# Attention probability-value product moved to split float32r operands, with single-buffered V and KV tiles and reordered projection jobs

A Trainium2 kernel in raw Bass, reviewed for correctness before it was run.

## The reference

~~~python
import jax, jax.numpy as jnp
from jax import lax
import numpy as np
D_MODEL = 1024
BATCH = 1
SEQ = 1024
DEPTH = 1
DEC_BATCH = 8
DEC_SEQ = 1
PAST_LEN = 2048
PAGE_SIZE = 128
N_HEADS = 16
HEAD_DIM = 64
N_KV_HEADS = 4
GROUP = N_HEADS // N_KV_HEADS
ATTN_WIDTH = N_HEADS * HEAD_DIM
KV_WIDTH = N_KV_HEADS * HEAD_DIM
WINDOW = 128
ATTN_BLOCK = WINDOW
ATTN_SCALE = HEAD_DIM ** -0.5
NEG_BIG = -1e30
SGU_CHUNK = 128
SGU_WIDTH = D_MODEL
SGU_GROUPS = 8
SGU_GROUP_DIM = SGU_WIDTH // SGU_GROUPS
D_FF = 4 * D_MODEL
EPS = 1e-6
IN_SIZES = (SGU_WIDTH, SGU_WIDTH, ATTN_WIDTH, KV_WIDTH, KV_WIDTH, D_MODEL, D_MODEL)
IN_WIDTH = sum(IN_SIZES)
IN_OFFSETS = tuple(int(o) for o in np.cumsum(IN_SIZES)[:-1])
kernel_name = "hybrid_gated_sgu_swa_decoder_step"
def rmsnorm(x, g):
    xf = x.astype(jnp.float32)
    y = xf * lax.rsqrt(jnp.mean(xf * xf, axis=-1, keepdims=True) + EPS)
    return (y * g.astype(jnp.float32)).astype(x.dtype)
def alibi_slopes():
    h = jnp.arange(1, N_HEADS + 1, dtype=jnp.float32)
    return jnp.exp2(-8.0 * h / N_HEADS)
def in_proj(x, ln1_g, w_in):
    xn = rmsnorm(x, ln1_g)
    h = xn @ w_in
    u, v, q, k, va, ga, gb = jnp.split(h, IN_OFFSETS, axis=-1)
    u = jax.nn.gelu(u)
    v = jax.nn.gelu(v)
    lead = x.shape[:-1]
    q = q.reshape(lead + (N_KV_HEADS, GROUP, HEAD_DIM))
    k = k.reshape(lead + (N_KV_HEADS, HEAD_DIM))
    va = va.reshape(lead + (N_KV_HEADS, HEAD_DIM))
    return u, v, q, k, va, ga, gb
def sink_attend(q, k, v, dist, valid, sinks, slopes):
    s = jnp.einsum('...qhgd,...shd->...hgqs', q, k).astype(jnp.float32) * ATTN_SCALE
    s = s - slopes.reshape(N_KV_HEADS, GROUP, 1, 1) * dist.astype(jnp.float32)
    s = jnp.where(valid, s, NEG_BIG)
    sink = jnp.broadcast_to(sinks.astype(jnp.float32).reshape(N_KV_HEADS, GROUP, 1, 1), s.shape[:-1] + (1,))
    p = jax.nn.softmax(jnp.concatenate([s, sink], axis=-1), axis=-1)[..., :-1]
    return jnp.einsum('...hgqs,...shd->...qhgd', p.astype(v.dtype), v)
def swa_prompt(q, k, v, sinks, slopes):
    B, T = q.shape[0], q.shape[1]
    nb = T // ATTN_BLOCK
    qb = q.reshape(B, nb, ATTN_BLOCK, N_KV_HEADS, GROUP, HEAD_DIM)
    kb = k.reshape(B, nb, ATTN_BLOCK, N_KV_HEADS, HEAD_DIM)
    vb = v.reshape(B, nb, ATTN_BLOCK, N_KV_HEADS, HEAD_DIM)
    prev = lambda a: jnp.concatenate([jnp.zeros_like(a[:, :1]), a[:, :-1]], axis=1)
    kband = jnp.concatenate([prev(kb), kb], axis=2)
    vband = jnp.concatenate([prev(vb), vb], axis=2)
    qi = jnp.arange(ATTN_BLOCK)[:, None] + ATTN_BLOCK
    kj = jnp.arange(2 * ATTN_BLOCK)[None, :]
    diff = qi - kj
    blk = jnp.arange(nb)[:, None, None]
    key_ok = (blk * ATTN_BLOCK + kj[None] - ATTN_BLOCK) >= 0
    valid = (((diff >= 0) & (diff <= WINDOW))[None] & key_ok)[:, None, None]
    o = sink_attend(qb, kband, vband, diff, valid, sinks, slopes)
    w = min(WINDOW, T)
    return o.reshape(B, T, ATTN_WIDTH), k[:, T - w:], v[:, T - w:]
def swa_sample(q, k, v, cache_k, cache_v, sinks, slopes):
    T = q.shape[1]
    w_buf = cache_k.shape[1]
    kf = jnp.concatenate([cache_k, k], axis=1)
    vf = jnp.concatenate([cache_v, v], axis=1)
    diff = (jnp.arange(T)[:, None] + w_buf) - jnp.arange(w_buf + T)[None, :]
    valid = (diff >= 0) & (diff <= WINDOW)
    o = sink_attend(q, kf, vf, diff, valid, sinks, slopes)
    return o.reshape(q.shape[0], T, ATTN_WIDTH), kf[:, T:], vf[:, T:]
def causal_mix_matrix(sgu_w):
    mask = jnp.tril(jnp.ones((SGU_CHUNK, SGU_CHUNK), dtype=bool))
    return sgu_w * mask.astype(sgu_w.dtype)
def sgu_prompt(u, v, g, sgu_w, sgu_b):
    B, T, _ = v.shape
    nc = T // SGU_CHUNK
    vn = rmsnorm(v, g).reshape(B, nc, SGU_CHUNK, SGU_GROUPS, SGU_GROUP_DIM)
    mixed = jnp.einsum('gts,bcsgd->bctgd', causal_mix_matrix(sgu_w), vn) + sgu_b.T[None, None, :, :, None]
    return u * mixed.reshape(B, T, SGU_WIDTH)
def sgu_sample(u, v, g, sgu_w, sgu_b):
    Bd, T, _ = v.shape
    vn = rmsnorm(v, g)
    vg = vn.reshape(Bd, T, SGU_GROUPS, SGU_GROUP_DIM)
    w = causal_mix_matrix(sgu_w)[:, :T, :T]
    mixed = jnp.einsum('gts,bsgd->btgd', w, vg) + sgu_b[:, :T].T[None, :, :, None]
    return u * mixed.reshape(Bd, T, SGU_WIDTH), vn
def merge_and_ffn(x, a, b, ga, gb, w_oa, w_ob, w_out, ln2_g, w_up, w_down):
    h = jax.nn.sigmoid(ga) * (a @ w_oa) + jax.nn.sigmoid(gb) * (b @ w_ob)
    x = x + h @ w_out
    xn = rmsnorm(x, ln2_g)
    return x + jnp.square(jax.nn.relu(xn @ w_up)) @ w_down
def setup_inputs(seed: int = 0) -> dict:
    key = jax.random.key(seed)
    ks = jax.random.split(key, 20)
    nrm = lambda k, shape, scale: jax.random.normal(k, shape, jnp.float32) * scale
    gain = lambda k, shape: 1.0 + nrm(k, shape, 0.02)
    cache_shape = (DEPTH, DEC_BATCH, WINDOW, N_KV_HEADS, HEAD_DIM)
    return {
        "x_prompt": nrm(ks[0], (BATCH, SEQ, D_MODEL), 1.0),
        "x_sample": nrm(ks[1], (DEC_BATCH, DEC_SEQ, D_MODEL), 1.0),
        "cache_k_win": nrm(ks[2], cache_shape, 1.0),
        "cache_v_win": nrm(ks[3], cache_shape, 1.0),
        "ln1_g": gain(ks[4], (DEPTH, D_MODEL)),
        "w_in": nrm(ks[5], (DEPTH, D_MODEL, IN_WIDTH), D_MODEL ** -0.5),
        "sgu_norm_g": gain(ks[6], (DEPTH, SGU_WIDTH)),
        "sgu_w": nrm(ks[7], (DEPTH, SGU_GROUPS, SGU_CHUNK, SGU_CHUNK), 0.5 * SGU_CHUNK ** -0.5),
        "sgu_b": 1.0 + nrm(ks[8], (DEPTH, SGU_GROUPS, SGU_CHUNK), 0.1),
        "attn_sinks": nrm(ks[9], (DEPTH, N_HEADS), 1.0),
        "w_oa": nrm(ks[10], (DEPTH, SGU_WIDTH, D_MODEL), SGU_WIDTH ** -0.5),
        "w_ob": nrm(ks[11], (DEPTH, ATTN_WIDTH, D_MODEL), ATTN_WIDTH ** -0.5),
        "w_out": nrm(ks[12], (DEPTH, D_MODEL, D_MODEL), D_MODEL ** -0.5),
        "ln2_g": gain(ks[13], (DEPTH, D_MODEL)),
        "w_up": nrm(ks[14], (DEPTH, D_MODEL, D_FF), D_MODEL ** -0.5),
        "w_down": nrm(ks[15], (DEPTH, D_FF, D_MODEL), D_FF ** -0.5),
        "lnf_g": gain(ks[16], (D_MODEL,)),
    }
def reference(x_prompt, x_sample, cache_k_win, cache_v_win, ln1_g, w_in, sgu_norm_g, sgu_w, sgu_b,
              attn_sinks, w_oa, w_ob, w_out, ln2_g, w_up, w_down, lnf_g):
    slopes = alibi_slopes().astype(jnp.float32)
    xp, xs = x_prompt, x_sample
    kp_l, vp_l, ks_l, vs_l, sv_l = [], [], [], [], []
    for l in range(DEPTH):
        u, v, q, k, va, ga, gb = in_proj(xp, ln1_g[l], w_in[l])
        a = sgu_prompt(u, v, sgu_norm_g[l], sgu_w[l], sgu_b[l])
        b, kw, vw = swa_prompt(q, k, va, attn_sinks[l], slopes)
        xp = merge_and_ffn(xp, a, b, ga, gb, w_oa[l], w_ob[l], w_out[l], ln2_g[l], w_up[l], w_down[l])
        kp_l.append(kw)
        vp_l.append(vw)
        u, v, q, k, va, ga, gb = in_proj(xs, ln1_g[l], w_in[l])
        a, vrows = sgu_sample(u, v, sgu_norm_g[l], sgu_w[l], sgu_b[l])
        b, kw, vw = swa_sample(q, k, va, cache_k_win[l], cache_v_win[l], attn_sinks[l], slopes)
        xs = merge_and_ffn(xs, a, b, ga, gb, w_oa[l], w_ob[l], w_out[l], ln2_g[l], w_up[l], w_down[l])
        ks_l.append(kw)
        vs_l.append(vw)
        sv_l.append(vrows)
    y_prompt = rmsnorm(xp, lnf_g)
    y_sample = rmsnorm(xs, lnf_g)
    new_k_win_prompt = jnp.stack(kp_l)
    new_v_win_prompt = jnp.stack(vp_l)
    new_k_win_sample = jnp.stack(ks_l)
    new_v_win_sample = jnp.stack(vs_l)
    new_sgu_v_sample = jnp.stack(sv_l)
    return (y_prompt, y_sample, new_k_win_prompt, new_v_win_prompt, new_k_win_sample, new_v_win_sample, new_sgu_v_sample)
_drawn_inputs = setup_inputs
def setup_inputs(seed=0):
    import zlib
    import numpy as np
    out = dict(_drawn_inputs(seed))
    spreads = {}
    factors = {'ln1_g': 2.717, 'sgu_norm_g': 19.523, 'ln2_g': 3.099, 'lnf_g': 23.461, 'attn_sinks': 5.943}
    for name, (base, spread) in spreads.items():
        noise = np.random.default_rng([zlib.crc32(name.encode()), seed]).standard_normal(out[name].shape)
        drawn = base * np.exp(spread * noise) if base else spread * noise
        out[name] = __import__('jax').numpy.asarray(drawn.astype(out[name].dtype))
    for name, factor in factors.items():
        out[name] = (out[name] * factor).astype(out[name].dtype)
    return out
~~~

## The kernel before

This version passed the check below.

Parts that the change does not touch are left out, as marked.

~~~python
from contextlib import ExitStack
import concourse.bass as bass
from concourse import mybir
from concourse.alu_op_type import AluOpType as ALU
F32 = mybir.dt.float32
F32R = mybir.dt.float32r
ACT = mybir.ActivationFunctionType
ds = bass.ds
class Chain:
    def __init__(self, eng, sem):
        self.eng, self.sem, self.n, self.local, self.outer = eng, sem, 0, 0, []
    def link(self, instruction):
        instruction.then_inc(self.sem, 1)
        self.local += 1
        self.eng.wait_ge(self.sem, self.n + self.local)
    def enter(self, i, per):
        self.outer.append((self.n + self.local, per))
        self.n, self.local = self.n + self.local + i * per, 0
    def leave(self, turns):
        before, per = self.outer.pop()
        assert self.local == per, self.local
        self.n, self.local = before + turns * per, 0
def build_trunk(nc, x_prompt, x_sample, cache_k, cache_v, ln1_g, w_in, sgu_norm_g, sgu_w, sgu_b,
                sinks, w_oa, w_ob, w_out, ln2_g, w_up, w_down, lnf_g,
                y_prompt, y_sample, k_win_p, v_win_p, k_win_s, v_win_s, sgu_v_s, x_keep):
    P = 128
    SEQ, D = x_prompt.shape[1], x_prompt.shape[2]
    NB = x_sample.shape[0]
    T = SEQ + NB
    NT = 3
    TN = T // NT
    KT = D // P
    NBLK = SEQ // P
    NTOK = NBLK + 1
    W, NG, HD = cache_k.shape[2], cache_k.shape[3], cache_k.shape[4]
    H = sinks.shape[1]
    HPG = H // NG
    GS = sgu_w.shape[1]
    NC = w_up.shape[2] // D
    EPS = 1e-6
    SCALE = float(HD) ** -0.5
    ROWS = [P] * NBLK + [NB]
    assert T == NT * TN and TN <= 512 and W == P and HD == 64 and HPG == 4 and GS == KT and NB * H == P
    OU, OV, OQ = 0, D, 2 * D
    OK = OQ + H * HD
    OVA = OK + NG * HD
    OGA = OVA + NG * HD
    OGB = OGA + D
    w_in, w_oa, w_ob, w_out = w_in[0], w_oa[0], w_ob[0], w_out[0]
    w_up, w_down = w_up[0], w_down[0]
    RB = [(6, NBLK, NTOK), (7, 0, 4), (6, 4, NBLK)]
    JA = 0
    JB = JA + 3 * NG
    JW = JB + KT
    JC = JW + KT
    JD = JC + KT
    JE = JD + KT
    JF = JE + 2 * KT
    JG = JF + KT
    JN = JG + NC * 2 * KT
    NS = (JB + 3) * NT
    NU = NG * NBLK
    assert NBLK == 8 and KT == 8 and NT == 3 and NG % 2 == 0
    with ExitStack() as ctx:
# ... lines 65 to 76 left out
            return place(name, shape, dt, region(n))
        ACTB = KT * T * 4
        r_0, r_0b, r_1, r_2, r_3 = (region(ACTB) for _ in range(5))
        xn_hi = place("xn_hi", [P, KT, T], F32R, r_0)
        xn_lo = place("xn_lo", [P, KT, T], F32R, r_0b)
        h_hi = place("h_hi", [P, KT, T], F32R, r_0)
        h_lo = place("h_lo", [P, KT, T], F32R, r_0b)
        r_hi = place("r_hi", [P, KT, T], F32R, r_0)
        r_lo = place("r_lo", [P, KT, T], F32R, r_0b)
        x_stage = place("x_stage", [P, NTOK, D], F32, r_1)
        b_all = place("b_all", [P, KT, T], F32, r_1)
        b_lo = place("b_lo", [P, KT, T], F32R, r_1)
        mix = place("mix", [P, KT, T], F32, r_1)
        a_hi = place("a_hi", [P, KT, T], F32R, r_1)
        res = place("res", [P, KT, T], F32, r_1)
        q_st, k_hi, k_lo, v_dup = [], [], [], []
        for par, r_ in enumerate((r_2, r_3)):
            q_st.append(place(f"q_st{par}", [P, HPG, T], F32R, r_))
            k_hi.append(place(f"k_hi{par}", [P, T], F32R, r_ + 4 * HPG * T))
            k_lo.append(place(f"k_lo{par}", [P, T], F32R, r_ + 4 * (HPG + 1) * T))
            v_dup.append(place(f"v_dup{par}", [P, NBLK, 2 * HD], F32, r_ + 4 * (HPG + 2) * T))
        o = 4 * (HPG + 2) * T + 8 * NBLK * HD
        assert o + 4 * T <= ACTB
        kv_t0 = place("kv_t0", [P, T], F32, r_2 + o)
        p_t = place("p_t", [P, 2, HPG, P], F32, r_3 + o)
        YS = 4
        h_f = place("h_f", [P, KT, T], F32, r_2)
        xf_lo = place("xf_lo", [P, KT, T], F32R, r_2)
        y_t = place("y_t", [P, YS, D], F32, r_2)
        xg = place("xg", [P, 2, KT, P], F32, r_2 + 4 * D)
        x_t = place("x_t", [P, KT, T], F32, r_3)
        CB = NB * NG * HD * 4
        ck = place("ck", [P, NB, NG * HD], F32, r_3)
        cv = place("cv", [P, NB, NG * HD], F32, r_3 + CB)
        ck_t = place("ck_t", [HD, 2, NG, P], F32, r_3 + 2 * CB)
        o = r_3 + 2 * CB + 8 * NG * P
        st_sb = place("st_sb", [P, P], F32, o)
        prod_t = place("prod_t", [HD, NB, H], F32, o + 512)
        dbias = place("dbias", [P, W + 1], F32, o + 1024)
        dprob = place("dprob", [P, W + 2], F32, o + 1024 + 544)
        dp_t = place("dp_t", [P, NB, H], F32, o + 2624)
        dself = place("dself", [P, P], F32, o + 3136)
        d_o = place("d_o", [HD, NB, H], F32, o + 3648)
        assert o + 4160 <= r_3 + ACTB
        b_hi = place("b_hi", [P, KT, T], F32R, r_3)
        a_lo = place("a_lo", [P, KT, T], F32R, r_3)
        xf_hi = place("xf_hi", [P, KT, T], F32R, r_3)
        sgu_raw = place("sgu_raw", [P, GS, P], F32, r_3)
# ... lines 125 to 136 left out
        slopes, nsink = sb("slopes", [P, H]), sb("nsink", [P, H])
        nsink_g = sb("nsink_g", [P, HPG])
        slope_row, nsink_row = sb("slope_row", [P, 1]), sb("nsink_row", [P, 1])
        nmax, den, rden = (sb(n, [P, 2, HPG]) for n in ("nmax", "den", "rden"))
        dstat = sb("dstat", [P, 4])
        q_dec = sb("q_dec", [HD, NB, H])
        k_dec, v_dec = sb("k_dec", [HD, NG, NB]), sb("v_dec", [HD, NG, NB])
        wt00 = sb("wt00", [NB, GS])
        o_tmp = 4 * (T + D)
        r_s = region(o_tmp + 3 * T * 4)
        dist8 = place("dist8", [P, 2 * P], F32, r_s)
        abias = place("abias", [P, HPG, 2 * P], F32, r_s + 1024)
        SW = 2 * P + 1
        prob = place("prob", [P, 2, HPG, SW], F32, r_s + 1024 + 8 * HPG * P)
        o = r_s + 1024 + 8 * HPG * P + 8 * HPG * SW
        kv_t = [kv_t0, place("kv_t1", [P, T], F32, o)]
        kv_tail = place("kv_tail", [P, 2, 2 * HD], F32, o + 4 * T)
        assert o + 4 * T + 16 * HD <= at[0]
        wt = place("wt", [P, GS, P], F32, r_s)
        bb = place("bb", [P, GS, P], F32, r_s + 4 * D)
        rstd_b = place("rstd_b", [P, T], F32, r_s)
        gf_row = place("gf_row", [P, D], F32, r_s + 4 * T)
        tmp = place("tmp", [P, 2, T], F32, r_s + o_tmp)
        sq_sum = place("sq_sum", [P, T], F32, r_s + o_tmp + 8 * T)
        ps = ctx.enter_context(nc.psum_tensor("ps", [P, 8, 512], F32))
        def pset(s, rows=slice(0, P)):
            return ps[rows, 3 * s:3 * s + 3, 0:TN]
        def by3(ap):
            return ap.rearrange("p (b t) -> p b t", b=NT)
        def toks(t):
            return slice(t * P, t * P + ROWS[t])
        def sem(name):
            return ctx.enter_context(nc.semaphore(name))
# ... lines 170 to 211 left out
        def _(sp):
# ... lines 213 to 217 left out
                    sp.dma_start(dst[:, :], src.rearrange("(k p) -> p k", p=P)).then_inc(small_in, 16)
            sp.dma_start(nsink[:, :], sinks.to_broadcast([P, H])).then_inc(small_in, 16)
            for dst, src in ((k_win_s, cache_k), (v_win_s, cache_v)):
                sp.dma_start(dst[0, :, 0:W - 1].rearrange("b t g d -> b (t g d)"),
                             src[0, :, 1:W].rearrange("b t g d -> b (t g d)")).then_inc(win_stored, 16)
            def load(j, s, two):
                sp.wait_ge(w_split, j + 1)
                for dst, src in two:
                    sp.dma_start(dst, src).then_inc(w_loaded[s], 16)
            def load_block(j, s, w, row, col):
                halves = w[ds(row, D), ds(col, P)].rearrange("(two k p) n -> two p k n", two=2, p=P)
                load(j, s, [(raw[:, s, h * KT // 2:(h + 1) * KT // 2, :], halves[h]) for h in (1, 0)])
            with sp.Fori(0, NG // 2) as gp:
                for g2_ in range(2):
                    j, g, s = gp * 6 + 3 * g2_, gp * 2 + g2_, g2_ % 2
                    load(j, s, [(raw[:, s, :, half * HD:(half + 1) * HD],
                                 w_in[:, ds(g * HD + col, HD)].rearrange("(k p) n -> p k n", p=P))
                                for half, col in ((0, OK), (1, OVA))])
                    load_block(j + 1, 1 - s, w_in, 0, g * 2 * P + OQ)
                    load_block(j + 2, s, w_in, 0, g * 2 * P + P + OQ)
            for j0, w, col in ((JB, w_in, OGB), (JW, w_ob, 0)):
                with sp.Fori(0, KT // 2) as i:
                    for s in range(2):
                        load_block(i * 2 + j0 + s, s, w, 0, i * 2 * P + s * P + col)
            for j0, col in ((JC, OV), (JD, OU)):
                with sp.Fori(0, KT // 2) as i:
                    for s in range(2):
                        load_block(i * 2 + j0 + s, s, w_in, 0, i * 2 * P + s * P + col)
            with sp.Fori(JE // 2, JE // 2 + KT) as h:
                load_block(h * 2, 0, w_in, 0, (h - JE // 2) * P + OGA)
                load_block(h * 2 + 1, 1, w_oa, 0, (h - JE // 2) * P)
            with sp.Fori(0, KT // 2) as i:
                for s in range(2):
                    load_block(i * 2 + JF + s, s, w_out, 0, i * 2 * P + s * P)
            with sp.Fori(0, NC) as c:
                with sp.Fori(0, KT // 2) as i:
                    for s in range(2):
                        load_block(c * 2 * KT + i * 2 + JG + s, s, w_up, 0, c * D + i * 2 * P + s * P)
                with sp.Fori(0, KT // 2) as i:
                    for s in range(2):
# ... lines 258 to 268 left out
        def _(pool):
# ... lines 270 to 327 left out
            for u in range(NU):
# ... lines 329 to 331 left out
                unit(u, u % 2, u % NBLK)
            pool.wait_ge(pv_done, NU)
            nc.gpsimd.iota(dbias[:, :], pattern=[[8, W + 1]], base=-8 * W, channel_multiplier=0,
                           allow_small_or_imprecise_dtypes=True).then_inc(dbias_ready, 1)
# ... lines 336 to 376 left out
        def _(act):
            def copy(dst, src):
                return nc.scalar.activation(dst, src, ACT.Copy)
            def copy_scaled(dst, src, scale):
# ... lines 381 to 385 left out
            def w_high(j):
                act.wait_ge(w_loaded[j % 2], j // 2 * 32 + 32)
                if j >= 2:
                    act.wait_ge(job_done, j)
                copy(w_hi[:, j % 2], raw[:, j % 2]).then_inc(w_hi_ready, 1)
            def high(t):
                r = ROWS[t]
                act.wait_ge(xn_ready, t + 1)
                copy(xn_hi[:, :, toks(t)], xg[:, t % 2, :, 0:r]).then_inc(xhi_done, 1)
            for t in range(NTOK):
                r, first = ROWS[t], 2 * (t % 3)
# ... lines 397 to 401 left out
                act.wait_ge(xt_done, t + 1)
                copy(x_t[:, :, toks(t)], ps[:, first:first + 2, :].rearrange("p a (k q) -> p (a k) q", q=P)[:, :, 0:r]).then_inc(xt_moved, 1)
                if t >= 1:
                    high(t - 1)
                if t == NBLK - 3:
                    w_high(0)
            high(NTOK - 1)
            act.dma_start(x_keep.rearrange("(k p) t -> p k t", p=P), x_t[:, :, :]).then_inc(x_kept, 16)
            def split_hi(j, h, s):
                act.wait_ge(w_loaded[s], h * 32 + 32)
                act.wait_ge(job_done, j + 0)
                copy(w_hi[:, s], raw[:, s]).then_inc(w_hi_ready, 1)
            def bank_high(n):
                j, b = n // NT, n % NT
                cols = slice(b * TN, (b + 1) * TN)
                act.wait_ge(*((bank_done, 2 * j + b + 1) if b < 2 else (job_done, j + 2)))
                if j >= JB:
                    nc.scalar.activation(h_f[:, j - JB, cols], ps[:, b, 0:TN], ACT.Exp,
                                         scale=-1.0).then_inc(bank_hi if n < NS else gate_free, 1)
                    return
                par, pair = j // 3 % 2, j % 3 - 1
                if pair < 0:
                    copy(kv_t[par][:, cols], ps[:, b, 0:TN])
                    for half in range(2):
                        last = copy(k_hi[par][half * HD:(half + 1) * HD, cols], ps[0:HD, b, 0:TN])
                else:
                    for half in range(2):
                        last = copy(q_st[par][0:HD, 2 * pair + half, cols], ps[half * HD:(half + 1) * HD, b, 0:TN])
                last.then_inc(bank_hi, 1)
            def exps(u):
                slot, lo = u % 2, P if u % NBLK == 0 else 0
                act.wait_ge(scores_masked, u + 1)
                for h in range(HPG):
                    s_ = prob[:, slot, h, lo:SW]
                    last = nc.scalar.activation(s_, s_, ACT.Exp, scale=-1.0, bias=nmax[:, slot, h:h + 1],
                                                accum_out=den[:, slot, h:h + 1])
                last.then_inc(exp_done, 1)
            def move_pt(u):
                act.wait_ge(probs_turned, u + 1)
                if u >= 1:
                    act.wait_ge(pv_done, u)
                copy(p_t[:, 1, :, :], ps[:, 4 + 2 * (u % 2), :].rearrange("p (h q) -> p h q", h=HPG)).then_inc(pt_a, 1)
            def out(u):
                g, b = u // NBLK, u % NBLK
                act.wait_ge(pv_done, u + 1)
                for par in range(2):
                    rows = slice(par * HD, (par + 1) * HD)
                    src = ps[rows, 7, :].rearrange("p (t r q) -> p r t q", t=2, r=2)[:, par]
                    last = copy(b_all[rows, 2 * g:2 * g + 2, b * P:(b + 1) * P], src)
                last.then_inc(o_moved, 1)
            w_high(1)
            for n in range(3 * NT):
                bank_high(n)
                if n in (2, 5):
                    w_high(n // NT + 2)
            act.wait_ge(x_kept, 16)
            for u in range(NU):
# ... lines 459 to 470 left out
                if b == 3:
                    act.wait_ge(tail_ready, g * 2 + 2)
                    for kv, (wp, ws) in enumerate(((k_win_p, k_win_s), (v_win_p, v_win_s))):
                        act.dma_start(ws[0, :, W - 1].rearrange("b g d -> b (g d)")[:, g * HD:(g + 1) * HD],
                                      kv_tail[0:NB, 1, kv * HD:(kv + 1) * HD]).then_inc(tail_out, 16)
                        act.dma_start(wp[0, 0].rearrange("t g d -> t (g d)")[:, g * HD:(g + 1) * HD],
                                      kv_tail[:, 0, kv * HD:(kv + 1) * HD]).then_inc(tail_out, 16)
            act.wait_ge(pv_done, NU)
            for dst, src in ((ck, cache_k), (cv, cache_v)):
                act.dma_start(dst[:, :, :], src[0].rearrange("b w g d -> w b (g d)")).then_inc(cache_in, 16)
# ... lines 481 to 483 left out
            for b in range(NB):
                act.wait_ge(dk_turned, b + 1)
                if b >= 2:
                    act.wait_ge(dst_done, b - 1)
                copy(ck_t[:, b % 2, :, :], ps[0:HD, 6 + b % 2, :].rearrange("p (g w) -> p g w", g=NG)).then_inc(dk_moved, 1)
                if b % 2 == 1:
                    bank_high(NS + 2 + b // 2)
# ... lines 491 to 504 left out
            for k in range(KT):
                copy(b_hi[:, k, :], b_all[:, k, :]).then_inc(b_hi_ready, 1)
                if k in (3, 5, 7):
                    bank_high(NS + 12 + (k - 3) // 2)
# ... lines 509 to 543 left out
            with act.Fori(0, KT // 2) as i:
                for s in range(2):
# ... lines 546 to 550 left out
                    act.wait_ge(a_ready, n + 1)
                    copy(a_hi[:, ds(n, 1), :].rearrange("p a t -> p (a t)"), tmp[:, s, :]).then_inc(a_hi_ready, 1)
            gates(JE)
            def high_h(n):
                act.wait_ge(h_ready, n + 2)
                copy(h_hi[:, n, :], h_f[:, n, :]).then_inc(h_hi_ready, 1)
            for n in range(KT - 1):
                high_h(n)
# ... lines 559 to 562 left out
            with act.Fori(0, KT // 2) as i:
                for s in range(2):
# ... lines 565 to 568 left out
                    copy_scaled(xf_hi[:, ds(i * 2 + s, 1), :].rearrange("p a t -> p (a t)"),
                                res[:, ds(i * 2 + s, 1), :].rearrange("p a t -> p (a t)"),
                                g2[:, ds(i * 2 + s, 1)]).then_inc(xf_hi_ready, 1)
                    nc.scalar.activation(tmp[:, s, :], res[:, ds(i * 2 + s, 1), :].rearrange("p a t -> p (a t)"),
                                         ACT.Square).then_inc(sq_ready, 1)
            def high_r(c, i, s):
# ... lines 575 to 577 left out
                act.wait_ge(r_ready, m + 1)
                copy(r_hi[:, ds(i * 2 + s, 1), :].rearrange("p a t -> p (a t)"), tmp[:, s, :]).then_inc(r_hi_ready, 1)
            def chunk(c, first, last):
                jh = c * KT + JG // 2
                if first:
# ... lines 583 to 610 left out
        def _(dve):
            chain = Chain(dve, chain_v)
            tt, ts, cp = nc.vector.tensor_tensor, nc.vector.tensor_scalar, nc.vector.tensor_copy
            def split_lo(j, s):
                dve.wait_ge(w_hi_ready, j + 1)
                tt(w_lo[:, s], raw[:, s], w_hi[:, s].bitcast(F32), ALU.subtract).then_inc(w_split, 1)
            for t in range(NTOK):
                r = ROWS[t]
                dve.wait_ge(xg_done, t + 1)
                dve.wait_ge(rstd_spread, t + 1)
                x_ = xg[:, t % 2, :, 0:r]
                tt(x_, x_, ps[:, 6 + t % 2, 0:r].unsqueeze(1).to_broadcast([P, KT, r]), ALU.mult).then_inc(xn_ready, 1)
                dve.wait_ge(xhi_done, t + 1)
                tt(xn_lo[:, :, toks(t)], x_, xn_hi[:, :, toks(t)].bitcast(F32), ALU.subtract).then_inc(xn_done, 1)
                if t == NBLK - 4:
                    split_lo(0, 0)
            def bank_low(n):
                j, b = n // NT, n % NT
                cols = slice(b * TN, (b + 1) * TN)
                dve.wait_ge(bank_hi, n + 1)
                if j >= JB:
                    dve.sem_inc(bank_free, 1)
                    return
                par, g, pair = j // 3 % 2, j // 3, j % 3 - 1
                dec = slice(TN - NB, TN)
                for half in range(2):
                    rows = slice(half * HD, (half + 1) * HD)
                    if pair < 0:
                        last = tt(k_lo[par][rows, cols], ps[0:HD, b, 0:TN], k_hi[par][rows, cols].bitcast(F32), ALU.subtract)
                    else:
                        h = 2 * pair + half
                        last = tt(q_st[par][HD:P, h, cols], ps[rows, b, 0:TN], q_st[par][0:HD, h, cols].bitcast(F32), ALU.subtract)
                        if b == NT - 1:
                            last = cp(q_dec[:, :, g * HPG + h], ps[rows, b, dec])
                if pair < 0 and b == NT - 1:
                    cp(k_dec[:, g, :], ps[0:HD, b, dec])
                    last = cp(v_dec[:, g, :], ps[HD:P, b, dec])
                last.then_inc(bank_free, 1)
            def mask(u):
                slot, lo = u % 2, P if u % NBLK == 0 else 0
                dve.wait_ge(scores_ready, u + 1)
                if u >= 2:
                    dve.wait_ge(probs_turned, u - 1)
                if u % NBLK == 0:
                    dve.wait_ge(abias_ready, u // NBLK + 1)
                cp(prob[:, slot, :, 2 * P], nsink_g[:, :])
                for h in range(HPG):
                    c = (h % 2) * 2 * P
                    last = nc.vector.tensor_tensor_reduce(
                        out=prob[:, slot, h, lo:2 * P], in0=ps[:, 3 + 2 * slot + h // 2, c + lo:c + 2 * P],
                        in1=abias[:, h, lo:2 * P], scale=-SCALE, scalar=nsink_g[:, h:h + 1],
                        op0=ALU.add, op1=ALU.min, accum_out=nmax[:, slot, h:h + 1])
                last.then_inc(scores_masked, 1)
            def recip(u):
                dve.wait_ge(exp_done, u + 1)
                nc.vector.reciprocal(rden[:, u % 2, :], den[:, u % 2, :]).then_inc(rden_done, 1)
            def move_pt(u):
                dve.wait_ge(probs_turned, u + 1)
                if u >= 1:
                    dve.wait_ge(pv_done, u)
                if u % NBLK == 0:
                    dve.sem_inc(pt_v, 1)
                else:
                    cp(p_t[:, 0, :, :], ps[:, 3 + 2 * (u % 2), :].rearrange("p (h q) -> p h q", h=HPG)).then_inc(pt_v, 1)
            def move_v(g, n):
                dve.wait_ge(kv_turned, 3 * g + n + 1)
                if n == 1:
                    if g >= 1:
                        dve.wait_ge(tail_out, 64 * g)
                    cp(kv_tail[:, 0, :], ps[:, 7, 3 * P:4 * P]).then_inc(tail_ready, 1)
                for half in range(2):
                    last = cp(v_dup[g % 2][:, 4 * n:4 * n + 4, half * HD:(half + 1) * HD],
                              ps[:, 7, :].rearrange("p (t c) -> p t c", t=4)[:, :, HD:P])
                last.then_inc(v_moved, 1)
            split_lo(1, 1)
            dve.wait_ge(small_in, 48)
            ts(nsink[:, :], nsink[:, :], -1.0, None, ALU.mult).then_inc(nsink_ready, 1)
            for n in range(3 * NT):
                bank_low(n)
                if n in (2, 5):
                    split_lo(n // NT + 2, n // NT % 2)
            for u in range(NU):
                g, b = u // NBLK, u % NBLK
                n, j = (g + 1) * 3 * NT, (g + 1) * 3
                if b == 0:
                    mask(u)
                    recip(u)
                    bank_low(n)
# ... lines 699 to 702 left out
                if b == 2:
                    dve.wait_ge(kv_turned, 3 * g + 3)
                    cp(kv_tail[0:NB, 1, :], ps[0:NB, 7, 0:P]).then_inc(tail_ready, 1)
                move_pt(u)
                if b < NBLK - 1:
# ... lines 708 to 712 left out
            split_lo(JB + 4, 0)
            dve.wait_ge(pv_done, NU)
            for col, row in ((slopes, slope_row), (nsink, nsink_row)):
                chain.link(tt(dself[:, :].rearrange("p (b h) -> p b h", b=NB), ident[:, :].rearrange("p (b h) -> p b h", b=NB),
# ... lines 717 to 725 left out
            dve.wait_ge(dst_done, NB)
            cp(st_sb[:, :], ps[:, 5, 0:P]).then_inc(dst_moved, 1)
            split_lo(JB + 6, 0)
            dve.wait_ge(ds_ready, 1)
# ... lines 730 to 734 left out
            chain.link(ts(dprob[:, 0:W + 1], dprob[:, 0:W + 1], dstat[:, 2:3], None, ALU.mult))
            ts(dself[:, :], ident[:, :], dprob[:, W:W + 1], None, ALU.mult).then_inc(dprobs, 1)
            split_lo(JB + 7, 1)
            dve.wait_ge(dp_turned, 1)
            cp(dp_t[:, :, :].rearrange("p b h -> p (b h)"), ps[:, 3, 0:P]).then_inc(dp_moved, 1)
            dve.wait_ge(dpv_done, 1)
            vb = v_dec[:, :, :].rearrange("p g b -> p b g").unsqueeze(3).to_broadcast([HD, NB, NG, HPG])
# ... lines 742 to 749 left out
            for k in range(KT):
                dve.wait_ge(b_hi_ready, k + 1)
                tt(b_lo[:, k, :], b_all[:, k, :], b_hi[:, k, :].bitcast(F32), ALU.subtract).then_inc(b_split, 1)
            dve.wait_ge(gate_free, (JW - JB - 3) * NT)
            with dve.Fori(0, KT // 2) as i:
                chain.enter(i, 4)
                for s in range(2):
# ... lines 757 to 762 left out
                    dve.wait_ge(job_done, j + 2)
                    tt(by3(hn), by3(tmp[:, s, :]), pset(s), ALU.mult).then_inc(set_free[s], 1)
            chain.leave(KT // 2)
            def variances(bank):
# ... lines 767 to 769 left out
            with dve.Fori(0, KT // 2) as i:
                for s in range(2):
# ... lines 772 to 774 left out
                    v_ = mix[:, ds(i * 2 + s, 1), :].rearrange("p a t -> p (a t)")
                    tt(tmp[:, s, :], v_, v_, ALU.mult).then_inc(v_sq, 1)
            dve.wait_ge(sgu_in, 64)
            tt(wt_dec[:, :, :], ident[0:NB, 0:NB].unsqueeze(1).to_broadcast([NB, GS, NB]),
               wt00[:, :].unsqueeze(2).to_broadcast([NB, GS, NB]), ALU.mult)
            dve.wait_ge(wt_turned, 1)
            cp(wt[:, :, :], ps[:, 6:8, :].rearrange("p a (g q) -> p (a g) q", q=P)).then_inc(wt_ready, 1)
            def scale_mix(t):
                r, bank = ROWS[t], 4 + 2 * (t % 2)
# ... lines 784 to 790 left out
            dve.wait_ge(vn_ready, NTOK)
            tt(vs_out[:, :], vn[0:NB, NBLK % 2, :], gv_row[:, :], ALU.mult).then_inc(vs_ready, 1)
            dve.wait_ge(mix_ready, NTOK)
            dve.wait_ge(vs_stored, 16)
            with dve.Fori(0, KT // 2) as i:
                for s in range(2):
                    n = i * 2 + s
                    split_lo(i * 2 + JD + s + 1, 1 - s)
                    dve.wait_ge(set_free[s], i + JD // 2 + 2)
                    tt(tmp[:, s, :], tmp[:, s, :], mix[:, ds(n, 1), :].rearrange("p a t -> p (a t)"), ALU.mult).then_inc(a_ready, 1)
                    dve.wait_ge(a_hi_ready, n + 1)
                    tt(a_lo[:, ds(n, 1), :].rearrange("p a t -> p (a t)"), tmp[:, s, :],
                       a_hi[:, ds(n, 1), :].rearrange("p a t -> p (a t)").bitcast(F32), ALU.subtract).then_inc(a_lo_ready, 1)
            def gated(n):
                dve.wait_ge(set_free[0], n + JE // 2 + 2)
                dve.wait_ge(h_ready, n + 1)
                dve.wait_ge(job_done, n * 2 + JE + 3)
                tt(by3(tmp[:, 1, :]), by3(tmp[:, 0, :]), pset(1), ALU.mult).then_inc(set_free[1], 1)
            def low_h(n):
                dve.wait_ge(h_hi_ready, n + 1)
                tt(h_lo[:, n, :], h_f[:, n, :], h_hi[:, n, :].bitcast(F32), ALU.subtract).then_inc(h_split, 1)
            with dve.Fori(0, KT - 1) as n:
                j = n * 2 + JE
# ... lines 814 to 822 left out
            def add_res(n, s):
                r_ = by3(res[:, ds(n, 1), :].rearrange("p a t -> p (a t)"))
                tt(r_, pset(s), r_, ALU.add).then_inc(set_free[s], 1)
            with dve.Fori(0, KT // 2) as i:
                for s in range(2):
# ... lines 828 to 834 left out
                    nc.vector.scalar_tensor_tensor(
                        out=xf_lo[:, ds(i * 2 + s, 1), :].rearrange("p a t -> p (a t)"),
                        in0=res[:, ds(i * 2 + s, 1), :].rearrange("p a t -> p (a t)"), scalar=g2[:, ds(i * 2 + s, 1)],
                        in1=xf_hi[:, ds(i * 2 + s, 1), :].rearrange("p a t -> p (a t)").bitcast(F32),
                        op0=ALU.mult, op1=ALU.subtract).then_inc(xf_split, 1)
            split_lo(JG + 1, 1)
            dve.wait_ge(ss_ready, 1)
            variances(6).then_inc(var_ready, 1)
            split_lo(JG + 2, 0)
            for n, (bank, t0, t1) in enumerate(RB):
                dve.wait_ge(rb_ready, n + 1)
                w_ = min(t1 * P, T) - t0 * P
                cp(rstd_b[:, t0 * P:t0 * P + w_], ps[:, bank, 0:w_]).then_inc(rb_moved, 1)
            dve.wait_ge(rb_moved, len(RB))
            def low_r(c, i, s):
# ... lines 850 to 856 left out
                tt(r_lo[:, ds(i * 2 + s, 1), :].rearrange("p a t -> p (a t)"), tmp[:, s, :],
                   r_hi[:, ds(i * 2 + s, 1), :].rearrange("p a t -> p (a t)").bitcast(F32),
                   ALU.subtract).then_inc(r_split, 1)
            def chunk(c, first, last):
                if first:
                    low_r(c, 0, 0)
# ... lines 863 to 896 left out
        def _(pe):
            mm = nc.tensor.matmul
            def turn(out, in_, r=P):
                return nc.tensor.transpose(out, in_, ident[0:r, 0:r])
            def job(j, h, s, hi, lo, ready=None, banks_first=False):
                pe.wait_ge(w_split, j + 3)
                pe.wait_ge(set_free[s], h + 1)
# ... lines 904 to 916 left out
                last.then_inc(job_done, 1)
            def bank(j, n, s, b, ready=None):
                if b == 0:
                    pe.wait_ge(w_split, j + 3)
# ... lines 921 to 924 left out
                for k in range(KT):
                    for p, (w, x) in enumerate(((w_hi, xn_hi), (w_hi, xn_lo), (w_lo, xn_hi))):
                        last = mm(ps[:, b, 0:TN], w[:, s, k, :], x[:, k, b * TN:(b + 1) * TN],
                                  start=(k == 0 and p == 0), stop=(k == KT - 1 and p == 2))
                last.then_inc(bank_done if b < NT - 1 else job_done, 1)
            def spread_rstd(place_, t):
                r = ROWS[t]
# ... lines 932 to 953 left out
            def scores(u, n0, par, b):
                lo, slot = P if b == 0 else 0, b % 2
                if b in (0, 2, 5):
                    pe.wait_ge(bank_free, n0 + NT + 6 + ((b + 1) * P - 1) // TN + 1)
                pe.wait_ge(pt_a, u + 1)
                pe.wait_ge(pt_v, u + 1)
                keys = slice((b - 1) * P + lo, (b + 1) * P)
                for h in range(HPG):
                    c = (h % 2) * 2 * P
                    for n, k_ in enumerate((k_hi[par], k_lo[par])):
                        last = mm(ps[:, 3 + 2 * slot + h // 2, c + lo:c + 2 * P], q_st[par][:, h, b * P:(b + 1) * P],
                                  k_[:, keys], start=(n == 0), stop=(n == 1))
                last.then_inc(scores_ready, 1)
            def turn_probs(u, b):
                pe.wait_ge(probs_ready, u + 1)
                for kb in range(1 if b == 0 else 0, 2):
                    for h in range(HPG):
                        last = turn(ps[:, 3 + 2 * (b % 2) + kb, h * P:(h + 1) * P], prob[:, b % 2, h, kb * P:(kb + 1) * P])
                last.then_inc(probs_turned, 1)
            def values(u, par, b):
                pe.wait_ge(pt_a, u + 3)
                pe.wait_ge(pt_v, u + 3)
                pe.wait_ge(o_moved, u + 1)
                first = 1 if b == 0 else 0
                for kb in range(first, 2):
                    last = mm(ps[:, 7, :], v_dup[par][:, b - 1 + kb, :], p_t[:, kb, :, :].rearrange("p h q -> p (h q)"),
                              start=(kb == first), stop=(kb == 1))
                last.then_inc(pv_done, 1)
            for n in range(1, 3 * NT):
                b = n % NT
                bank(n // NT, n, n // NT % 2, b, ready=min(NTOK, -(-(b + 1) * TN // P)))
            with pe.Fori(0, NG // 2) as gp:
                for par in range(2):
                    g, u0 = gp * 2 + par, gp * 2 * NBLK + par * NBLK
                    n0 = gp * 6 * NT + par * 3 * NT
                    def next_bank(m):
                        bank(gp * 6 + 3 * par + 3 + m // NT, n0 + 3 * NT + m, (par + 1 + m // NT) % 2, m % NT)
                    scores(u0, n0, par, 0)
                    next_bank(0)
                    for b in range(NBLK):
                        if b + 1 < NBLK:
                            scores(u0 + b + 1, n0, par, b + 1)
                        if b < 2:
                            pe.wait_ge(o_moved, u0 + b + 1)
                            for t in range(4):
                                last = turn(ps[:, 7, t * P:(t + 1) * P], kv_t[par][:, (4 * b + t) * P:(4 * b + t + 1) * P])
                            last.then_inc(kv_turned, 1)
                        if b == 2:
                            pe.wait_ge(o_moved, u0 + b + 1)
                            turn(ps[0:NB, 7, 0:P], kv_t[par][:, SEQ:T]).then_inc(kv_turned, 1)
                        turn_probs(u0 + b, b)
                        next_bank(b + 1)
                        if b < 2:
                            pe.wait_ge(v_moved, g * 2 + b + 1)
                        if b == 2:
                            pe.wait_ge(tail_ready, g * 2 + 2)
                        values(u0 + b, par, b)
            def gate_bank(m):
                if m < NT:
                    pe.wait_ge(bank_free, NS + m + 1)
                else:
                    pe.wait_ge(gate_free, m - NT + 1)
                n = NS + m
                bank(n // NT, None, n // NT % 2, n % NT)
            gate_bank(0)
            gate_bank(1)
# ... lines 1020 to 1046 left out
            turn(ps[:, 3, 0:P], dprob[:, 0:W])
            mm(ps[0:HD, 7, 0:P], ones[:, 0:HD], dself[:, :], start=True, stop=True).then_inc(dp_turned, 1)
            gate_bank(9)
            pe.wait_ge(dp_moved, 1)
# ... lines 1051 to 1115 left out
            def up(c, i, s, wait=True):
                job(c * 2 * KT + i * 2 + JG + s, c * KT + i + JG // 2, s, xf_hi, xf_lo,
                    (lambda k: pe.wait_ge(xf_split, k + 1)) if wait else None)
            def down(c):
                with pe.Fori(0, KT // 2) as i:
# ... lines 1121 to 1153 left out
_INS = ["x_prompt", "x_sample", "cache_k_win", "cache_v_win", "ln1_g", "w_in", "sgu_norm_g", "sgu_w", "sgu_b",
        "attn_sinks", "w_oa", "w_ob", "w_out", "ln2_g", "w_up", "w_down", "lnf_g"]
def kernel(**inputs):
# ... lines 1157 to 1161 left out
    for name in _INS:
        a = np.ascontiguousarray(inputs[name])
        arrays["in_" + name] = a
        ins.append(nc.dram_tensor("in_" + name, a.shape, mybir.dt.from_np(a.dtype), kind="ExternalInput").ap())
# ... lines 1166 to 1170 left out
    outs = [nc.dram_tensor("out_" + name, shape, F32, kind="ExternalOutput").ap() for name, shape in shapes]
    x_keep = nc.dram_tensor("x_keep", (xp[2], xp[1] + xs[0]), F32, kind="Internal").ap()
# ... lines 1173 to 1176 left out
~~~

## The change

The P·V product of the prompt attention was a plain fp32 matmul. This version splits V and the transposed probabilities into float32r high and low parts and accumulates three float32r products in PSUM, as the projection matmuls of the kernel already do. To make room, the doubled V tiles become one `v_hi`/`v_lo` pair and `kv_t` becomes a single tile. Each group's projection jobs now run as Q pair 0, KV, Q pair 1, so that the next group's KV job comes after the current group's KV transposes.

~~~diff
--- before.py
+++ after.py
@@ -88,18 +88,19 @@
         b_lo = place("b_lo", [P, KT, T], F32R, r_1)
         mix = place("mix", [P, KT, T], F32, r_1)
         a_hi = place("a_hi", [P, KT, T], F32R, r_1)
         res = place("res", [P, KT, T], F32, r_1)
-        q_st, k_hi, k_lo, v_dup = [], [], [], []
+        q_st, k_hi, k_lo = [], [], []
         for par, r_ in enumerate((r_2, r_3)):
             q_st.append(place(f"q_st{par}", [P, HPG, T], F32R, r_))
             k_hi.append(place(f"k_hi{par}", [P, T], F32R, r_ + 4 * HPG * T))
             k_lo.append(place(f"k_lo{par}", [P, T], F32R, r_ + 4 * (HPG + 1) * T))
-            v_dup.append(place(f"v_dup{par}", [P, NBLK, 2 * HD], F32, r_ + 4 * (HPG + 2) * T))
         o = 4 * (HPG + 2) * T + 8 * NBLK * HD
         assert o + 4 * T <= ACTB
-        kv_t0 = place("kv_t0", [P, T], F32, r_2 + o)
-        p_t = place("p_t", [P, 2, HPG, P], F32, r_3 + o)
+        v_hi = place("v_hi", [P, NBLK, 2 * HD], F32R, r_2 + 4 * (HPG + 2) * T)
+        v_lo = place("v_lo", [P, NBLK, 2 * HD], F32R, r_3 + 4 * (HPG + 2) * T)
+        kv_t = place("kv_t", [P, T], F32, r_2 + o)
+        pt_hi = place("pt_hi", [P, 2, HPG, P], F32R, r_3 + o)
         YS = 4
         h_f = place("h_f", [P, KT, T], F32, r_2)
         xf_lo = place("xf_lo", [P, KT, T], F32R, r_2)
         y_t = place("y_t", [P, YS, D], F32, r_2)
@@ -148,9 +149,9 @@
         abias = place("abias", [P, HPG, 2 * P], F32, r_s + 1024)
         SW = 2 * P + 1
         prob = place("prob", [P, 2, HPG, SW], F32, r_s + 1024 + 8 * HPG * P)
         o = r_s + 1024 + 8 * HPG * P + 8 * HPG * SW
-        kv_t = [kv_t0, place("kv_t1", [P, T], F32, o)]
+        pt_lo = place("pt_lo", [P, 2, HPG, P], F32R, o)
         kv_tail = place("kv_tail", [P, 2, 2 * HD], F32, o + 4 * T)
         assert o + 4 * T + 16 * HD <= at[0]
         wt = place("wt", [P, GS, P], F32, r_s)
         bb = place("bb", [P, GS, P], F32, r_s + 4 * D)
@@ -229,12 +230,12 @@
                 load(j, s, [(raw[:, s, h * KT // 2:(h + 1) * KT // 2, :], halves[h]) for h in (1, 0)])
             with sp.Fori(0, NG // 2) as gp:
                 for g2_ in range(2):
                     j, g, s = gp * 6 + 3 * g2_, gp * 2 + g2_, g2_ % 2
-                    load(j, s, [(raw[:, s, :, half * HD:(half + 1) * HD],
-                                 w_in[:, ds(g * HD + col, HD)].rearrange("(k p) n -> p k n", p=P))
-                                for half, col in ((0, OK), (1, OVA))])
-                    load_block(j + 1, 1 - s, w_in, 0, g * 2 * P + OQ)
+                    load_block(j, s, w_in, 0, g * 2 * P + OQ)
+                    load(j + 1, 1 - s, [(raw[:, 1 - s, :, half * HD:(half + 1) * HD],
+                                         w_in[:, ds(g * HD + col, HD)].rearrange("(k p) n -> p k n", p=P))
+                                        for half, col in ((0, OK), (1, OVA))])
                     load_block(j + 2, s, w_in, 0, g * 2 * P + P + OQ)
             for j0, w, col in ((JB, w_in, OGB), (JW, w_ob, 0)):
                 with sp.Fori(0, KT // 2) as i:
                     for s in range(2):
@@ -418,11 +419,11 @@
                 if j >= JB:
                     nc.scalar.activation(h_f[:, j - JB, cols], ps[:, b, 0:TN], ACT.Exp,
                                          scale=-1.0).then_inc(bank_hi if n < NS else gate_free, 1)
                     return
-                par, pair = j // 3 % 2, j % 3 - 1
+                par, pair = j // 3 % 2, (0, -1, 1)[j % 3]
                 if pair < 0:
-                    copy(kv_t[par][:, cols], ps[:, b, 0:TN])
+                    copy(kv_t[:, cols], ps[:, b, 0:TN])
                     for half in range(2):
                         last = copy(k_hi[par][half * HD:(half + 1) * HD, cols], ps[0:HD, b, 0:TN])
                 else:
                     for half in range(2):
@@ -439,9 +440,11 @@
             def move_pt(u):
                 act.wait_ge(probs_turned, u + 1)
                 if u >= 1:
                     act.wait_ge(pv_done, u)
-                copy(p_t[:, 1, :, :], ps[:, 4 + 2 * (u % 2), :].rearrange("p (h q) -> p h q", h=HPG)).then_inc(pt_a, 1)
+                for kb in range(1 if u % NBLK == 0 else 0, 2):
+                    last = copy(pt_hi[:, kb, :, :], ps[:, 3 + kb + 2 * (u % 2), :].rearrange("p (h q) -> p h q", h=HPG))
+                last.then_inc(pt_a, 1)
             def out(u):
                 g, b = u // NBLK, u % NBLK
                 act.wait_ge(pv_done, u + 1)
                 for par in range(2):
@@ -630,9 +633,9 @@
                 dve.wait_ge(bank_hi, n + 1)
                 if j >= JB:
                     dve.sem_inc(bank_free, 1)
                     return
-                par, g, pair = j // 3 % 2, j // 3, j % 3 - 1
+                par, g, pair = j // 3 % 2, j // 3, (0, -1, 1)[j % 3]
                 dec = slice(TN - NB, TN)
                 for half in range(2):
                     rows = slice(half * HD, (half + 1) * HD)
                     if pair < 0:
@@ -664,24 +667,25 @@
             def recip(u):
                 dve.wait_ge(exp_done, u + 1)
                 nc.vector.reciprocal(rden[:, u % 2, :], den[:, u % 2, :]).then_inc(rden_done, 1)
             def move_pt(u):
-                dve.wait_ge(probs_turned, u + 1)
-                if u >= 1:
-                    dve.wait_ge(pv_done, u)
-                if u % NBLK == 0:
-                    dve.sem_inc(pt_v, 1)
-                else:
-                    cp(p_t[:, 0, :, :], ps[:, 3 + 2 * (u % 2), :].rearrange("p (h q) -> p h q", h=HPG)).then_inc(pt_v, 1)
+                dve.wait_ge(pt_a, u + 3)
+                for kb in range(1 if u % NBLK == 0 else 0, 2):
+                    last = tt(pt_lo[:, kb, :, :], ps[:, 3 + kb + 2 * (u % 2), :].rearrange("p (h q) -> p h q", h=HPG),
+                              pt_hi[:, kb, :, :].bitcast(F32), ALU.subtract)
+                last.then_inc(pt_v, 1)
             def move_v(g, n):
                 dve.wait_ge(kv_turned, 3 * g + n + 1)
                 if n == 1:
                     if g >= 1:
                         dve.wait_ge(tail_out, 64 * g)
                     cp(kv_tail[:, 0, :], ps[:, 7, 3 * P:4 * P]).then_inc(tail_ready, 1)
-                for half in range(2):
-                    last = cp(v_dup[g % 2][:, 4 * n:4 * n + 4, half * HD:(half + 1) * HD],
-                              ps[:, 7, :].rearrange("p (t c) -> p t c", t=4)[:, :, HD:P])
+                v_ = ps[:, 7, :].rearrange("p (t c) -> p t c", t=4)[:, :, HD:P]
+                twice = [(slice(None), slice(4 * n, 4 * n + 4), slice(half * HD, (half + 1) * HD)) for half in range(2)]
+                cp(v_hi[twice[0]], v_)
+                chain.link(cp(v_hi[twice[1]], v_))
+                for at_ in twice:
+                    last = tt(v_lo[at_], v_, v_hi[at_].bitcast(F32), ALU.subtract)
                 last.then_inc(v_moved, 1)
             split_lo(1, 1)
             dve.wait_ge(small_in, 48)
             ts(nsink[:, :], nsink[:, :], -1.0, None, ALU.mult).then_inc(nsink_ready, 1)
@@ -975,10 +979,11 @@
                 pe.wait_ge(pt_v, u + 3)
                 pe.wait_ge(o_moved, u + 1)
                 first = 1 if b == 0 else 0
                 for kb in range(first, 2):
-                    last = mm(ps[:, 7, :], v_dup[par][:, b - 1 + kb, :], p_t[:, kb, :, :].rearrange("p h q -> p (h q)"),
-                              start=(kb == first), stop=(kb == 1))
+                    for n, (v_, p_) in enumerate(((v_hi, pt_hi), (v_hi, pt_lo), (v_lo, pt_hi))):
+                        last = mm(ps[:, 7, :], v_[:, b - 1 + kb, :], p_[:, kb, :, :].rearrange("p h q -> p (h q)"),
+                                  start=(kb == first and n == 0), stop=(kb == 1 and n == 2))
                 last.then_inc(pv_done, 1)
             for n in range(1, 3 * NT):
                 b = n % NT
                 bank(n // NT, n, n // NT % 2, b, ready=min(NTOK, -(-(b + 1) * TN // P)))
@@ -995,13 +1000,13 @@
                             scores(u0 + b + 1, n0, par, b + 1)
                         if b < 2:
                             pe.wait_ge(o_moved, u0 + b + 1)
                             for t in range(4):
-                                last = turn(ps[:, 7, t * P:(t + 1) * P], kv_t[par][:, (4 * b + t) * P:(4 * b + t + 1) * P])
+                                last = turn(ps[:, 7, t * P:(t + 1) * P], kv_t[:, (4 * b + t) * P:(4 * b + t + 1) * P])
                             last.then_inc(kv_turned, 1)
                         if b == 2:
                             pe.wait_ge(o_moved, u0 + b + 1)
-                            turn(ps[0:NB, 7, 0:P], kv_t[par][:, SEQ:T]).then_inc(kv_turned, 1)
+                            turn(ps[0:NB, 7, 0:P], kv_t[:, SEQ:T]).then_inc(kv_turned, 1)
                         turn_probs(u0 + b, b)
                         next_bank(b + 1)
                         if b < 2:
                             pe.wait_ge(v_moved, g * 2 + b + 1)
~~~

## The check

The check is the build for the chip, then a run in the instruction-level simulator with its race detector on. The run must end, and the outputs must be finite and agree with the reference within bounds. The ways it can end:

A. it passes
B. a data race: two accesses to the same memory (SBUF, PSUM or DRAM) that nothing orders, a PSUM bank conflict among them
C. a semaphore race: a wait that different increments can meet, or an increment or clear that is not ordered with a wait and can change what the wait sees
D. deadlock or hang: instructions wait on each other for ever, whether the build finds the cycle, the simulator stops, or the run times out
E. NaN or inf turns up in an output or on the way
F. wrong values: finite, but they differ from the reference by more than the check allows
G. a read of memory that was never written or still holds another tile's data, or an access out of bounds
H. the build refuses the kernel: no space, an operand or instruction that the hardware rules do not allow, or a check of the builder such as low-precision accumulation
I. the chip stops the program with an error

## The review, before the run

**Single `kv_t`.** PE reads it at b=0, 1 and 2. The next group's KV banks are now m=3..5, and `next_bank(3)` is issued at b=2 after the tail `turn`. ACT overwrites `kv_t` only after `bank_done` for that bank, so PE order covers the reuse. For the read, `scores` at b=0 waits for `bank_free` past bank 6 of the group, so all three KV banks are in place. Safe.

**Single `v_hi`/`v_lo`.** `move_v(g, 0)` waits on `kv_turned`. That transpose waits on `o_moved >= u0+1`, so the previous group's last PV is finished. PE waits on `v_moved` before `values`. Inside `move_v`, the subtract follows `chain.link` on the second copy. Safe.

**`v_lo` in r_3 over `x_t`.** The first write is in group 0, while the `x_keep` DMA might still be reading. DVE passes `recip(0)` first, which needs `exp_done`, and ACT gives that only after `act.wait_ge(x_kept, 16)`. Safe.

**`pt_hi`/`pt_lo`.** ACT waits for `pv_done >= u` and DVE waits for `pt_a >= u+3`. `scores(u+2)` and `values(u)` wait on both counters. ACT and DVE read the same PSUM bank one after the other, so they do not collide. `pt_lo` is 4096 bytes in the 4128 that `kv_t1` held. At b=0 the kb=0 half is neither written nor read.

**`h_f` rows written during group 3.** Rows 0..2 end at r_2+12384, and `v_hi` starts at r_2+24768. Safe.

**Deadlock.** DVE `move_pt(u)` now follows ACT's. That closes a cycle only if DVE masks u+1 after `move_pt(u)` while ACT runs `exps(u+1)` before its own. The line counts of the omitted loops suggest the mask comes earlier.

**Numerics and shapes.** The weight loads match the `(0, -1, 1)[j % 3]` map, with 32 increments per job. The three-product start/stop flags are right. The V copy on DVE writes a float32r tile, so the residual should be meaningful.

**Job order at the start, the place that deserves the least trust.**
- `xg` lies at r_2 + 4·D, which is bytes 4096..12288 of r_2.
- `q_st0` starts at r_2 with 4128 bytes per head, so head 1 covers 4128..8256.
- Before, job 0 was KV. Its ACT writes went to `k_hi0` (from 16512) and `kv_t0` (from 28864), clear of `xg`.
- Now job 0 is Q pair 0. `bank_high(0)` writes head 1, columns 0..343, at bytes 4128..5504 on partitions 0..63.

The last token tile is t=8, slot 0, with 8 rows. DVE computes `tt(xn_lo[:, :, toks(t)], x_, xn_hi...)` from `xg[:, 0, k, 0:8]`, at bytes 4096+512k to 4128+512k. For k=1 and k=2 these are 4608..4640 and 5120..5152, inside the ACT write. `bank_high(1)` covers 5504..6880 and meets k=3, 4 and 5.

That DVE read starts after ACT's own `xhi_done`. ACT then issues the `x_keep` DMA, runs `w_high(1)`, which waits only on a weight load, and waits for `bank_done >= 1`.

Bank 0 spans 344 columns and needs only three token tiles. Its weight split happens at t=4. It is peeled out of `for n in range(1, 3 * NT)`, so it is evidently issued before that loop. Bank 1 is given `ready` = 6. Only bank 2 requires `xn_done` 9.

In the visible lines nothing orders the last `xn_lo` read before the `q_st0` write. In the old order Q pair 0 was bank 3, whose PE write waits for `bank_free` from DVE's `bank_low(0)`, after the read in program order. The 64-element-per-partition read probably finishes early in practice, so values would survive, but an ordering detector should report it. It is safe only if an omitted PE line makes bank 0 wait for all nine tiles.

A 0.26, B 0.60, C 0.02, D 0.04, E 0.01, F 0.03, G 0.01, H 0.03, I 0.00.

Forecast: B.

## The result

The version failed with a data race.

~~~text
RaceCondition: Single-core race (core 0)
WRITE(q_st0_61) without proper synchronization with prior op READ(xg_74) which is DVE instruction #19, but this WRITE is only synchronized with DVE instructions through #18.
Prior Instruction I-2333 : DVE TensorTensor wait:S[xhi_done]>=9 out=[dt.float32r@xn_lo_50_set+1024:[[8256, 128], [1032, 8], [1, 8]]] in=[dt.float32@xg_74_set:[[2048, 128], [128, 8], [1, 8]], dt.float32@xn_hi_49_set+1024:[[8256, 128], [1032, 8], [1, 8]]] op=AluOpType.subtract  update:S[xn_done]++1
Current Instruction I-981 : ACT Activation out=[dt.float32r@q_st0_61_set+1032:[[4128, 64], [1, 344]]] in=[dt.float32@ps_set+262144:[[4096, 64], [1, 344]], 0, 1, 0] func=ActivationFunctionType.Copy  update:S[bank_hi]++1
~~~

## The repair

A later version passed the same check. Against the failing version:

~~~diff
--- before.py
+++ after.py
@@ -447,18 +447,19 @@
             def out(u):
                 g, b = u // NBLK, u % NBLK
                 act.wait_ge(pv_done, u + 1)
                 for par in range(2):
                     rows = slice(par * HD, (par + 1) * HD)
                     src = ps[rows, 7, :].rearrange("p (t r q) -> p r t q", t=2, r=2)[:, par]
                     last = copy(b_all[rows, 2 * g:2 * g + 2, b * P:(b + 1) * P], src)
                 last.then_inc(o_moved, 1)
             w_high(1)
+            act.wait_ge(xn_done, NTOK)
             for n in range(3 * NT):
                 bank_high(n)
                 if n in (2, 5):
                     w_high(n // NT + 2)
             act.wait_ge(x_kept, 16)
             for u in range(NU):
                 g, b = u // NBLK, u % NBLK
                 n, j = (g + 1) * 3 * NT, (g + 1) * 3
                 if b == 0:
~~~

## Why

**The overlay.** Two tiles share bytes in region `r_2`.

- `xg = place("xg", [P, 2, KT, P], F32, r_2 + 4 * D)` occupies bytes 4096 to 12288 of each partition.
- `q_st0` starts at `r_2` with T = 1032 floats per head, so head 1 occupies bytes 4128 to 8256.

`xg` is the staging tile of the opening token loop. Its last reader is the subtract of tile t = 8, which reads slot 0, 8 rows wide. For each k those bytes are 4096 + 512k to 4128 + 512k.

**What the change moved.** Before, job 0 was the KV job. Its ACT and DVE writes in `r_2` went to `k_hi0` (from 16512), `k_lo0` (from 20640) and `kv_t0` (from 28864). All lie above `xg`.

The change sets `pair = j // 3 % 2, (0, -1, 1)[j % 3]` in place of `j % 3 - 1` and loads the Q block as job 0. `bank_high(0)` therefore writes `q_st0` first. Its half = 1 copy writes head 1, columns 0 to 343, which is bytes 4128 to 5504 on 64 partitions. That covers the last tile's reads at k = 1 (4608 to 4640) and k = 2 (5120 to 5152).

**How the message comes about.**

- The write has output offset 1032, 64 partitions and 344 columns. Its input offset 262144 is 64 · 4096, so it reads bank 0 from partition 64. This is the second copy of `bank_high(0)`.
- The read waits for `xhi_done` >= 9 and writes `xn_lo` at column 1024, so it is the t = 8 subtract.
- In the DVE code two instructions per tile, plus `split_lo(0, 0)` after t = 4, make the t = 8 multiply number 18 and its subtract number 19.

ACT's strongest printed knowledge of DVE is `act.wait_ge(xn_ready, t + 1)` in `high(8)`. The multiply, number 18, raises that semaphore. Number 19 raises `xn_done`, and ACT did not wait on it. `w_high(1)` waits only for a weight load.

The `bank_done` wait reaches ACT through PE. Bank 0 spans 344 columns and needs three token tiles. The message confirms that this path carries nothing beyond number 18.

In the old order Q pair 0 was job 1. PE starts that job after `pe.wait_ge(w_split, j + 3)`. If `w_split` starts at 2, as the waits on it suggest, that needs `split_lo(1, 1)`, which DVE issues after its token loop. The version before passed.

**The repair.** It adds one line, `act.wait_ge(xn_done, NTOK)`, after `w_high(1)` and before the `bank_high` loop. Each of the nine subtracts raises `xn_done` once on completion and NTOK is 9, so every DVE read of `xg` is finished before ACT writes `q_st0`. This is a real ordering, so it cures the fault. No DVE instruction in the token loop needs anything from ACT past this point, so it adds no cycle, and the repaired version passed.

The `v_hi`/`v_lo` pair, the `pt_hi`/`pt_lo` pair, the single `kv_t` and the three-product `values` loop have nothing to do with the message. The repair leaves them as they are.

**Not settled.** The failing run stopped at this pair. Whether the writes of bank 1 (bytes 5504 to 6880, over k = 3, 4 and 5) would also have been reported was not shown. The one wait covers them as well.

## On a chip

The engines run independently, so the harm is possible: a late read would take Q values in place of the normalised x, so `xn_lo` for the eight sample tokens would hold Q minus `xn_hi` at those places, finite and wrong. By the timings in the Trainium skill's "VectorE: DVE Perf Modes" and "ScalarE: Activation LUTs", the 64-element subtract takes roughly 0.2 µs, while ACT first spends about 1 µs on the 1024-element copy of `w_high(1)`, so the read would usually finish first. That is an estimate from the code and those pages; no chip run is shown.

## The review in hindsight

The review was right in letter and place. The deciding step was to compute the byte ranges of `xg` and `q_st0` inside `r_2`, then ask what the new job 0 writes that the old job 0 did not. It then listed every wait between ACT's last `xhi_done` and `bank_high(0)` and found none that covers the t = 8 subtract. The predicted bytes, columns, partition count and instruction pair agree with the tool's message.

One support rests on a line that is not printed. For the safety of the old order it cites a PE wait on `bank_free` before bank 3, but in `bank` that wait is not among the printed lines. The printed `pe.wait_ge(w_split, j + 3)`, together with `split_lo(1, 1)` placed after the DVE token loop, gives the same order from visible code if the semaphore starts at 2.

The 0.26 left for a pass rested on an omitted PE line that might have made bank 0 wait for all nine tiles. The message rules that out.

## What to carry to other kernels

When jobs or loop stages are reordered, recompute for the first trip which overlaid regions the new first job writes, and compare their byte ranges with the staging tiles of the phase before. An overlay can be safe only because a different job used to come first.

A wait on another engine's semaphore does not cover instructions that come after the one that raised it. If the last reader of a buffer is one instruction later, wait on the semaphore which that reader raises, as `xn_done` does here.
